# A change to a kernel

A Trainium2 kernel in raw Bass for eight cores. Each change is traced through the code before it is run; then its result is given, and at the end why.

## The inputs

From the reference program:

~~~python
D_MODEL = 1024
BATCH = 8
SEQ = 2048
DEPTH = 2
DEC_BATCH = 128
DEC_SEQ = 1
PAST_LEN = 16384
N_META = 16
POOL_WIDTH = D_MODEL // 2
POOL_WINDOWS = (2, 4, 8, 16)
POOL_GROUPS = len(POOL_WINDOWS)
POOL_GROUP_IN = POOL_WIDTH // POOL_GROUPS
POOL_GROUP_OUT = D_MODEL // POOL_GROUPS
POOL_HIST = max(POOL_WINDOWS) - 1
SSM_WIDTH = D_MODEL // 2
SSM_GROUP_CH = 16
SSM_GROUPS = SSM_WIDTH // SSM_GROUP_CH
SSM_STATE = 64
D_FF = 2816
CONV_W = 3
RMS_EPS = 1e-6
DT_MIN = 1e-3
DT_MAX = 1e-1
IN_COLS = POOL_WIDTH + SSM_WIDTH + 2 * D_MODEL
def setup_inputs(seed: int = 0) -> dict:
    key = jax.random.key(seed)
    ks = jax.random.split(key, 32)
    f32 = jnp.float32
    nrm = lambda k, shape, s: jax.random.normal(k, shape, f32) * s
    n_idx = jnp.arange(SSM_STATE, dtype=f32)
    return {
        "x_prompt": nrm(ks[0], (BATCH, SEQ, D_MODEL), 1.0),
        "x_sample": nrm(ks[1], (DEC_BATCH, DEC_SEQ, D_MODEL), 1.0),
        "state_pool": nrm(ks[2], (DEPTH, DEC_BATCH, POOL_HIST, POOL_WIDTH), 1.0),
        "state_ssm_re": nrm(ks[3], (DEPTH, DEC_BATCH, SSM_GROUPS, SSM_STATE), 0.5),
        "state_ssm_im": nrm(ks[4], (DEPTH, DEC_BATCH, SSM_GROUPS, SSM_STATE), 0.5),
        "state_conv": nrm(ks[5], (DEPTH, DEC_BATCH, CONV_W - 1, D_FF), 1.0),
        "meta_tokens": nrm(ks[6], (N_META, D_MODEL), 1.0),
        "norm1_g": 1.0 + nrm(ks[7], (DEPTH, D_MODEL), 0.01),
        "w_in": nrm(ks[8], (DEPTH, D_MODEL, IN_COLS), D_MODEL ** -0.5),
        "pool_w": nrm(ks[9], (DEPTH, POOL_GROUPS, POOL_GROUP_IN, POOL_GROUP_OUT), POOL_GROUP_IN ** -0.5),
        "pool_scale": 1.0 + nrm(ks[10], (DEPTH, D_MODEL), 0.1),
        "ssm_A_re": -0.5 + nrm(ks[11], (DEPTH, SSM_GROUPS, SSM_STATE), 0.01),
        "ssm_A_im": math.pi * n_idx + nrm(ks[12], (DEPTH, SSM_GROUPS, SSM_STATE), 0.01),
        "ssm_log_dt": jax.random.uniform(ks[13], (DEPTH, SSM_GROUPS), f32,
                                         math.log(DT_MIN), math.log(DT_MAX)),
        "ssm_B_re": nrm(ks[14], (DEPTH, SSM_GROUPS, SSM_STATE, SSM_GROUP_CH), SSM_GROUP_CH ** -0.5),
        "ssm_B_im": nrm(ks[15], (DEPTH, SSM_GROUPS, SSM_STATE, SSM_GROUP_CH), SSM_GROUP_CH ** -0.5),
        "ssm_C_re": nrm(ks[16], (DEPTH, SSM_GROUPS, SSM_GROUP_CH, SSM_STATE), SSM_STATE ** -0.5),
        "ssm_C_im": nrm(ks[17], (DEPTH, SSM_GROUPS, SSM_GROUP_CH, SSM_STATE), SSM_STATE ** -0.5),
        "ssm_D": nrm(ks[18], (DEPTH, SSM_WIDTH), 1.0),
        "w_glu": nrm(ks[19], (DEPTH, SSM_WIDTH, 2 * D_MODEL), SSM_WIDTH ** -0.5),
        "w_out": nrm(ks[20], (DEPTH, D_MODEL, D_MODEL), D_MODEL ** -0.5),
        "norm2_g": 1.0 + nrm(ks[21], (DEPTH, D_MODEL), 0.01),
        "w_up": nrm(ks[22], (DEPTH, D_MODEL, 2 * D_FF), D_MODEL ** -0.5),
        "conv_w": nrm(ks[23], (DEPTH, CONV_W, D_FF), CONV_W ** -0.5),
        "conv_b": nrm(ks[24], (DEPTH, D_FF), 0.02),
        "w_down": nrm(ks[25], (DEPTH, D_FF, D_MODEL), D_FF ** -0.5),
        "norm_f_g": 1.0 + nrm(ks[26], (D_MODEL,), 0.01),
    }
~~~

## The kernel

This version passes the check below. Parts that the changes do not touch are left out, as marked.

~~~python
import numpy as np
from contextlib import ExitStack
import concourse.bass as bass
import concourse.mybir as mybir
from concourse.bass_utils import run_bass_kernel_spmd
F32 = mybir.dt.float32
BF16 = mybir.dt.bfloat16
I32 = mybir.dt.int32
ALU = mybir.AluOpType
AF = mybir.ActivationFunctionType
AX = mybir.AxisListType
NCORES = 8
D = 1024
KT = 8
L = 2
DFF = 2816
FT = 22
NMETA = 16
SEQ = 2048
NPR = NMETA + SEQ
NSM = 16
NTOK = NPR + NSM
NBLK = 3
NU = NBLK * L
CH = 86
TBP = CH * 8
TWO_PI = float(2.0 * np.pi)
NK = 19
KLIST = [0, 1, 2, 3, 4, 5, 6, 7, 8, -8, -7, 7, 6, 5, 4, 3, 2, 1, 0]
V_N1, V_N2, V_NF, V_PSC, V_SSD, V_CW, V_CB, V_END = 0, 16, 32, 40, 56, 64, 196, 240
NTM = TBP + NSM
CB = CH + NSM
WT = 4 + 8 + 4 + FT
class Alloc:
    def __init__(self, nc):
        self.nc = nc
        self.base = (nc.sbuf_base + 63) // 64 * 64
        self.top = nc.sbuf_top
        self.cur = self.base
        self.off = {}
    def size(self, shape, dt):
        n = 1
        for s in shape[1:]:
            n *= s
        return (n * (2 if dt == BF16 else 4) + 63) // 64 * 64
    def new(self, name, shape, dt=F32):
        self.off[name] = self.cur
        self.cur += self.size(shape, dt)
        assert self.cur <= self.top, ("SBUF overflow", name, self.cur, self.top)
        return self.nc.alloc_sbuf_tensor_at(name, shape, dt, offset=self.off[name])
    def at(self, name, shape, dt, off):
        end = off + self.size(shape, dt)
        assert end <= self.top, ("SBUF overflow", name, end, self.top)
        self.off[name] = off
        return self.nc.alloc_sbuf_tensor_at(name, shape, dt, offset=off), end
def halves(nt):
    h = nt // 2
    return [(0, h), (h, nt - h)]
def tokens(b):
    return TBP + (NSM if b == NBLK - 1 else 0)
def build_program():
    nc = bass.Bass("TRN2", target_bir_lowering=False)
    def dram_in(n, s):
        return nc.dram_tensor(n, list(s), F32, kind="ExternalInput").ap()
    def dram_out(n, s):
        return nc.dram_tensor(n, list(s), F32, kind="ExternalOutput").ap()
# ... lines 67 to 93 left out
    o_cp = dram_out("o_cp", [128, L, FT, 2])
    o_csn = dram_out("o_csn", [128, L, FT, 16])
    o_csh = dram_out("o_csh", [L, 16, 1, DFF])
    scr1 = nc.dram_tensor("scr1", [512, 8, 102], BF16, kind="Internal").ap()
    scr2 = nc.dram_tensor("scr2", [512, 8, 102], BF16, kind="Internal").ap()
    A = Alloc(nc)
    xT = A.new("xT", [128, KT, NTM])
    hT = A.new("hT", [128, KT, NTM], BF16)
    rstd = A.new("rstd", [128, NTM])
    vecs = A.new("vecs", [128, V_END])
    ident = A.new("ident", [128, 128])
# ... lines 105 to 115 left out
    hinit = A.new("hinit", [128, 2, 16])
    tini = A.new("tini", [128, 2, 16])
    uhist = A.new("uhist", [128, L, 4, 16])
    ghist = A.new("ghist", [128, L, FT, 2])
    fpad = A.new("fpad", [128, 1])
    wW = [A.new("wW%d" % i, [128, KT, 256], BF16) for i in range(3)]
    zone = A.cur
# ... lines 123 to 132 left out
    Hp = A.new("Hp", [128, 2, 2, 16, CB], BF16)
# ... lines 134 to 152 left out
    mg, o_ = A.at("mg", [128, KT, NTM], BF16, A.off["usT"])
    assert o_ <= A.off["Gt"]
    a_ff, cur = A.at("a_ff", [128, FT, NTM], BF16, zone)
    gS, cbf, gcb, vS, wD = [], [], [], [], []
    for part, name, cols in ((gS, "gS", 2 + NTM), (cbf, "cb", NTM), (gcb, "gc", NTM), (vS, "vS", NTM)):
        for i in range(2):
            t, cur = A.at(name + str(i), [128, cols], F32, cur)
            part.append(t)
    for i in range(2):
        t, cur = A.at("wD%d" % i, [128, FT, 128], BF16, cur)
        wD.append(t)
    stcs, cur = A.at("stcs", [128, FT, 16, 2], F32, cur)
    yT, _ = A.at("yT", [128, KT, NTM], F32, zone)
    sA, sB, sC = [], [], []
    cur = zone
    for l in range(L):
        t, cur = A.at("sA%d" % l, [128, 3, 16], F32, cur)
        sA.append(t)
        t, cur = A.at("sB%d" % l, [128, 2, 16, 16], F32, cur)
        sB.append(t)
        t, cur = A.at("sC%d" % l, [128, 2, 16, 16], F32, cur)
        sC.append(t)
    kk, cur = A.at("kk", [128, 16, NK], F32, cur)
    cc, cur = A.at("cc", [128, 16, CH], F32, cur)
    t16 = []
    for i in range(12):
        t, cur = A.at("t16_%d" % i, [128, 16], F32, cur)
# ... lines 180 to 182 left out
        t, cur = A.at("pk%d" % i, [128, 16, NK], F32, cur)
        pk.append(t)
    pki, cur = A.at("pki", [128, 16, NK], I32, cur)
    PWr, cur = A.at("PWr", [128, 16, NK], F32, cur)
    PWi, cur = A.at("PWi", [128, 16, NK], F32, cur)
    bbr, cur = A.at("bbr", [128, 16, 16], F32, cur)
    bbi, cur = A.at("bbi", [128, 16, 16], F32, cur)
    BTr, cur = A.at("BTr", [128, 16, 128], F32, cur)
    BTi, cur = A.at("BTi", [128, 16, 128], F32, cur)
    Ccr, cur = A.at("Ccr", [128, 16, 128], F32, cur)
    Cci, cur = A.at("Cci", [128, 16, 128], F32, cur)
    RCr, cur = A.at("RCr", [128, 16, 128], F32, cur)
    RCn = Ccr
    Z1, cur = A.at("Z1", [128, 16, 128], F32, cur)
    Z2, cur = A.at("Z2", [128, 16, 128], F32, cur)
# ... lines 198 to 204 left out
    banks = [nc.alloc_psum_tensor("pb%d" % i, [128, 512], F32) for i in range(8)]
    def V(c0):
        return vecs[:, c0:c0 + 1]
    es = ExitStack()
    def sem(n):
        return es.enter_context(nc.semaphore(n))
# ... lines 211 to 214 left out
    s_out = sem("out_stored")
    s_ohs = sem("hs_new_stored")
    s_psn = sem("usn_stored")
    s_csn = [sem("g_sample_stored%d" % i) for i in range(2)]
    s_y = [sem("y_stored%d" % i) for i in range(2)]
    s_w = [sem("wW_landed%d" % i) for i in range(3)]
    s_wg = [sem("wG_landed%d" % i) for i in range(2)]
# ... lines 222 to 230 left out
    s_init = sem("dve_init")
    s_dc = sem("dve_chain")
# ... lines 233 to 244 left out
    s_hT = sem("dve_hT")
# ... lines 246 to 266 left out
    s_po = sem("pe_out")
    s_xo = sem("dve_x_out")
    s_pg = sem("pe_up")
    s_gh = sem("dve_ghist_in")
    s_g = sem("act_g_out")
    s_v = sem("act_v_out")
    s_cb = sem("act_cb")
    s_cc = sem("dve_conv")
    s_gc = sem("act_gelu")
    s_af = sem("dve_aff")
# ... lines 277 to 281 left out
    def phase_mix(u):
        return 1 + 2 * u + u // L
    def phase_ffn(u):
        return phase_mix(u) + 1
    def phase_fin(b):
        return phase_ffn(L * b + L - 1) + 1
    def w_done(i):
        u, k = divmod(i, WT)
        if k < 4:
            return s_pu, 16 * u + 4 * (k + 1)
        if k < 12:
            return s_pm, 80 * u + 10 * (k - 3)
        if k < 16:
            return s_po, 16 * u + 4 * (k - 11)
        return s_pg, 4 * FT * u + 4 * (k - 15)
# ... lines 297 to 302 left out
    def norm_r(b, l, second):
        return 5 * b + 2 * l + second
    def sp_program(e):
# ... lines 306 to 317 left out
        n_out = 0
# ... lines 319 to 325 left out
        for b in range(NBLK):
            last = b == NBLK - 1
            cb = CB if last else CH
            for l in range(L):
                u = L * b + l
                for t in range(4):
# ... lines 332 to 337 left out
                    for s in range(8):
                        e.dma_start(out=U8[16 * s:16 * s + 16, 8 * t:8 * t + 8, 0:cb],
                                    in_=v1[:, 8 * t:8 * t + 8, s, 0:cb]).then_inc(s_u8[t], 16)
                if last:
                    e.wait_ge(s_up, 8 * (u + 1))
                    e.dma_start(out=hsT[:], in_=stp_d[:, l]).then_inc(s_hst, 16)
                    e.wait_ge(s_hpe, 2 * (l + 1))
                    e.dma_start(out=o_hp[:, l], in_=Hend[:, l]).then_inc(s_out, 16)
                    n_out += 16
                    e.dma_start(out=h0s[:], in_=sth_d[:, l]).then_inc(s_h0, 16)
                    e.wait_ge(s_hsn, l + 1)
                    e.dma_start(out=o_hs[:, l], in_=hs_new[:]).then_inc(s_ohs, 16)
                    for g in range(4):
                        e.wait_ge(s_uh, 4 * l + g + 1)
                        e.dma_start(out=o_pp[:, l, g, :], in_=uhist[:, l, g, 1:16]).then_inc(s_out, 16)
                        n_out += 16
                    for g in range(4):
# ... lines 355 to 357 left out
                for j in range(8):
                    e.dma_start(out=v2[:, :, j, 0:cb], in_=Y8[16 * j:16 * j + 16, :, 0:cb]).then_inc(s_scr2, 16)
                e.wait_ge(s_scr2, 128 * (u + 1))
                for t in range(4):
                    e.dma_start(out=ysT[:, t, :, 0:cb], in_=scr2[t * 128:(t + 1) * 128, :, 0:cb]).then_inc(s_ysl[t], 16)
                if last:
                    e.wait_ge(s_fence, phase_mix(u) + 1)
                    e.dma_start(out=stcs[:], in_=stc_d[:, l]).then_inc(s_stc, 16)
                    for j in range(FT):
                        e.wait_ge(s_cc, FT * u + j + 1)
                        e.wait_ge(s_g, 2 * (FT * u + j + 1))
                        e.dma_start(out=o_csn[:, l, j, :], in_=gS[j % 2][:, 2 + TBP:2 + TBP + NSM]).then_inc(s_csn[j % 2], 16)
                        e.dma_start(out=o_cp[:, l, j, :], in_=ghist[:, l, j, :]).then_inc(s_out, 16)
                        n_out += 16
            if not last:
                nt2 = tokens(b + 1)
                for m in range(KT):
# ... lines 375 to 378 left out
                    e.dma_start(out=xT[:, m, 0:nt2],
                                in_=x_tT[m * 128:(m + 1) * 128, (b + 1) * TBP:(b + 1) * TBP + nt2]).then_inc(s_x, 16)
            nt = tokens(b)
            for m in range(KT):
                e.wait_ge(s_yf, 8 * b + m + 1)
                e.dma_start(out=y_allT[m * 128:(m + 1) * 128, b * TBP:b * TBP + nt], in_=ysg[m % 2][:, 0:nt]).then_inc(s_y[m % 2], 16)
        e.wait_ge(s_out, n_out)
        e.wait_ge(s_ohs, 16 * L)
        e.wait_ge(s_psn, 64 * L)
        for i in range(2):
            e.wait_ge(s_csn[i], 16 * L * FT // 2)
        e.wait_ge(s_y[0], 64 * NBLK)
        e.wait_ge(s_y[1], 64 * NBLK)
    def pool_program(e):
        def load_w(i):
            u, k = divmod(i, WT)
            l = u % L
            if i >= 3:
                e.wait_ge(*w_done(i - 3))
            t, s = wW[i % 3], s_w[i % 3]
            vin = w_in[l].rearrange("(kt p) c -> p kt c", p=128)
            if k < 4:
                c0 = (2, 3, 0, 1)[k] * 256
                e.dma_start(out=t[:], in_=vin[:, :, c0:c0 + 256]).then_inc(s, 16)
            elif k < 12:
                m = k - 4
                e.dma_start(out=t[:, :, 0:128], in_=vin[:, :, 1024 + m * 128:1152 + m * 128]).then_inc(s, 16)
                e.dma_start(out=t[:, :, 128:256], in_=vin[:, :, 2048 + m * 128:2176 + m * 128]).then_inc(s, 16)
            elif k < 16:
                m = 2 * (k - 12)
                e.dma_start(out=t[:], in_=w_out[l].rearrange("(kt p) c -> p kt c", p=128)[:, :, m * 128:m * 128 + 256]).then_inc(s, 16)
            else:
                j = k - 16
                vup = w_up[l].rearrange("(kt p) c -> p kt c", p=128)
                e.dma_start(out=t[:, :, 0:128], in_=vup[:, :, j * 128:(j + 1) * 128]).then_inc(s, 16)
                e.dma_start(out=t[:, :, 128:256], in_=vup[:, :, DFF + j * 128:DFF + (j + 1) * 128]).then_inc(s, 16)
        def load_g(u, m):
            if m >= 2:
                e.wait_ge(s_pm, 80 * u + 10 * (m - 1))
            v = w_glu[u % L].rearrange("(kt p) c -> p kt c", p=128)
            e.dma_start(out=wG[m % 2][:, :, 0:128], in_=v[:, :, m * 128:(m + 1) * 128]).then_inc(s_wg[m % 2], 16)
            e.dma_start(out=wG[m % 2][:, :, 128:256], in_=v[:, :, 1024 + m * 128:1152 + m * 128]).then_inc(s_wg[m % 2], 16)
        def load_d(u, m):
            if m >= 2:
                e.wait_ge(s_pd, 16 * u + 2 * (m - 1))
            v = w_down[u % L].rearrange("(kt p) c -> p kt c", p=128)
            e.dma_start(out=wD[m % 2][:], in_=v[:, :, m * 128:(m + 1) * 128]).then_inc(s_wd[m % 2], 16)
        for i in range(3):
            load_w(i)
        for u in range(NU):
            i0 = u * WT
            e.wait_ge(s_fence, phase_mix(u))
            e.dma_start(out=wP[:], in_=pool_w[u % L].rearrange("g p c -> p g c")).then_inc(s_wp, 16)
            load_g(u, 0)
            load_g(u, 1)
            for k in range(WT):
                if k == 16:
                    e.wait_ge(s_fence, phase_ffn(u))
                    load_d(u, 0)
                    load_d(u, 1)
                if i0 + k + 3 < NU * WT:
                    load_w(i0 + k + 3)
                if 4 <= k < 10:
                    load_g(u, k - 2)
            for m in range(2, 8):
                load_d(u, m)
    def pe_program(e):
        freed = [None] * 8
        at = [0]
        def bank(s, n):
            i = at[0] % 8
            at[0] += 1
            if freed[i] is not None:
                e.wait_ge(*freed[i])
            freed[i] = (s, n)
            return banks[i]
# ... lines 455 to 473 left out
        def stats(r, hv):
            for hi, (c0, n) in enumerate(hv):
                pt = bank(s_rt, 2 * r + hi + 1)
                e.wait_ge(s_sqa, 12 * r + 6 * hi + 6)
                e.wait_ge(s_sqd, 4 * r + 2 * hi + 2)
                for m in range(KT):
                    ins = e.matmul(pt[:, 0:n], lhsT=ones[:], rhs=sq[:, m, c0:c0 + n], start=m == 0, stop=m == KT - 1)
                ins.then_inc(s_pst, 1)
        for b in range(NBLK):
# ... lines 483 to 485 left out
            for l in range(L):
# ... lines 487 to 489 left out
                for cg in range(4):
# ... lines 491 to 493 left out
                    for ci in range(2):
                        for hi, (c0, n) in enumerate(hv):
                            z = 4 * (cg % 2) + 2 * ci + hi
                            pt = bank(s_us if cg < 2 else s_up, 8 * u + z + 1)
                            for k in range(KT):
                                if cg == 0 and ci == 0:
                                    e.wait_ge(s_hT, 16 * q1 + 8 * hi + k + 1)
                                ins = e.matmul(pt[:, 0:n], lhsT=wt[:, k, ci * 128:(ci + 1) * 128], rhs=hT[:, k, c0:c0 + n],
                                               start=k == 0, stop=k == KT - 1)
                            ins.then_inc(s_pu, 1)
                for q in range(8):
# ... lines 505 to 528 left out
                for m in range(KT):
# ... lines 530 to 533 left out
                    for hi, (c0, n) in enumerate(hv):
                        z = 16 * u + 2 * m + hi
                        sl = slice(c0, c0 + n)
                        p_gp = bank(s_sg, 3 * z + 1)
                        for k in range(KT):
                            ins = e.matmul(p_gp[:, 0:n], lhsT=wt[:, k, 0:128], rhs=hT[:, k, sl], start=k == 0, stop=k == KT - 1)
                        ins.then_inc(s_pm, 1)
                        p_gs = bank(s_sg, 3 * z + 2)
                        for k in range(KT):
                            ins = e.matmul(p_gs[:, 0:n], lhsT=wt[:, k, 128:256], rhs=hT[:, k, sl], start=k == 0, stop=k == KT - 1)
                        ins.then_inc(s_pm, 1)
                        p_yp = bank(s_mz, 2 * z + 1)
                        e.wait_ge(s_dT, 4 * u + m // 2 + 1)
# ... lines 547 to 569 left out
                for j in range(FT):
                    i = u * WT + 16 + j
                    wt = wW[i % 3]
                    e.wait_ge(s_w[i % 3], w_landed[i])
                    for hi, (c0, n) in enumerate(hv):
                        z = 2 * (FT * u + j) + hi
                        p_g = bank(s_g, z + 1)
                        for k in range(KT):
                            if j == 0:
                                e.wait_ge(s_hT, 16 * q2 + 8 * hi + k + 1)
                            ins = e.matmul(p_g[:, 0:n], lhsT=wt[:, k, 0:128], rhs=hT[:, k, c0:c0 + n], start=k == 0, stop=k == KT - 1)
                        ins.then_inc(s_pg, 1)
                        p_v = bank(s_v, z + 1)
                        for k in range(KT):
                            ins = e.matmul(p_v[:, 0:n], lhsT=wt[:, k, 128:256], rhs=hT[:, k, c0:c0 + n], start=k == 0, stop=k == KT - 1)
                        ins.then_inc(s_pg, 1)
                for m in range(KT):
                    wt = wD[m % 2]
                    e.wait_ge(s_wd[m % 2], 64 * u + 16 * (m // 2 + 1))
                    for hi, (c0, n) in enumerate(hv):
                        pt = bank(s_xd, 16 * u + 2 * m + hi + 1)
                        for k in range(FT):
                            if m == 0 and hi == 0 and k in (0, FT - 2):
                                e.wait_ge(s_af, FT * u + (FT - 2 if k == 0 else FT))
                            ins = e.matmul(pt[:, 0:n], lhsT=wt[:, k, :], rhs=a_ff[:, k, c0:c0 + n], start=k == 0, stop=k == FT - 1)
                        ins.then_inc(s_pd, 1)
            stats(5 * b + 4, hv)
    def act_program(e):
        for l in range(L):
            d0, a0 = 7 * l, 10 * l
            e.wait_ge(s_setl[l], 48)
            e.activation(out=t16[0][:], in_=sA[l][:, 2, :], func=AF.Exp).then_inc(s_sa, 1)
            e.wait_ge(s_sd, d0 + 1)
            e.activation(out=pk[0][:], in_=pk[0][:], func=AF.Exp).then_inc(s_sa, 1)
            e.wait_ge(s_sd, d0 + 2)
            e.activation(out=pk[3][:], in_=pk[2][:], func=AF.Sin, scale=TWO_PI).then_inc(s_sa, 1)
            e.wait_ge(s_sd, d0 + 3)
            e.activation(out=pk[4][:], in_=pk[5][:], func=AF.Sin, scale=TWO_PI).then_inc(s_sa, 1)
            e.wait_ge(s_sd, d0 + 4)
            e.activation(out=Ei[l][:], in_=Ei[l][:], func=AF.Sin, scale=TWO_PI).then_inc(s_sa, 1)
            e.wait_ge(s_sd, d0 + 5)
            e.activation(out=Er[l][:], in_=Er[l][:], func=AF.Sin, scale=TWO_PI).then_inc(s_sa, 1)
            e.wait_ge(s_sd, d0 + 6)
            e.copy(out=Cout[l][:, :, 0, :], in_=Ccr[:]).then_inc(s_sa, 1)
            e.wait_ge(s_sd, d0 + 7)
            e.copy(out=RCbr[0:64, :, 0, :], in_=RCr[0:64])
            e.copy(out=RCbr[64:128, :, 1, :], in_=RCr[64:128]).then_inc(s_sa, 1)
            e.copy(out=BTrb[:], in_=BTr[:]).then_inc(s_sa, 1)
            e.copy(out=BTib[:], in_=BTi[:]).then_inc(s_sa, 1)
            for ri in range(2):
                for q in range(4):
# ... lines 621 to 624 left out
        at = [16 * L]
        def bank(n=1):
            i = at[0] % 8
            at[0] += n
            return banks[i]
        def squares(r, hv, src):
            if r >= 1:
                e.wait_ge(s_pst, 2 * r)
            for hi, (c0, n) in enumerate(hv):
                for m in range(KT):
                    if m % 4 != 3:
                        e.activation(out=sq[:, m, c0:c0 + n], in_=src[:, m, c0:c0 + n], func=AF.Square).then_inc(s_sqa, 1)
        def roots(r, hv):
            for hi, (c0, n) in enumerate(hv):
                e.wait_ge(s_pst, 2 * r + hi + 1)
                e.activation(out=rt[:, c0:c0 + n], in_=bank()[:, 0:n], func=AF.Sqrt, scale=1.0 / D, bias=epsb[:]).then_inc(s_rt, 1)
        for b in range(NBLK):
# ... lines 642 to 645 left out
            for l in range(L):
# ... lines 647 to 672 left out
                for q in range(8):
                    pt = bank()
                    e.wait_ge(s_pt, 8 * u + q + 1)
                    if q == 0:
                        e.wait_ge(s_hp, 2 * u + 2)
                    e.copy(out=Y8[:, 4 * q:4 * q + 4, 0:cb], in_=pt[:].rearrange("p (g c) -> p g c", g=4)[:, :, 0:cb]).then_inc(s_y8, 1)
                for t in range(4):
                    e.wait_ge(s_yst, 4 * u + t + 1)
# ... lines 681 to 687 left out
                for m in range(KT):
                    for hi, (c0, n) in enumerate(hv):
# ... lines 690 to 693 left out
                        e.wait_ge(s_pm, 5 * z + 1)
                        e.activation(out=sg[hi][:, 0, 0:n], in_=p_gp[:, 0:n], func=AF.Sigmoid).then_inc(s_sg, 1)
                        e.wait_ge(s_pm, 5 * z + 2)
                        e.activation(out=sg[hi][:, 1, 0:n], in_=p_gs[:, 0:n], func=AF.Sigmoid).then_inc(s_sg, 1)
                        e.wait_ge(s_pm, 5 * z + 5)
                        e.activation(out=sg[hi][:, 2, 0:n], in_=p_z2[:, 0:n], func=AF.Sigmoid).then_inc(s_sg, 1)
                bank(16)
                e.wait_ge(s_fence, phase_ffn(u))
                squares(norm_r(b, l, 1), hv, xT)
                roots(norm_r(b, l, 1), hv)
                for j in range(FT):
                    f = FT * u + j
                    gs_, vs_, cb_, gc_ = gS[j % 2], vS[j % 2], cbf[j % 2], gcb[j % 2]
                    if j >= 2:
                        e.wait_ge(s_cc, f - 1)
                        e.wait_ge(s_af, f - 1)
                        if last:
                            e.wait_ge(s_csn[j % 2], 16 * (l * FT // 2 + j // 2))
                    for hi, (c0, n) in enumerate(hv):
                        z = 2 * f + hi
                        p_g, p_v = bank(), bank()
                        e.wait_ge(s_pg, 2 * z + 1)
                        e.copy(out=gs_[:, 2 + c0:2 + c0 + n], in_=p_g[:, 0:n]).then_inc(s_g, 1)
                        e.wait_ge(s_pg, 2 * z + 2)
                        e.copy(out=vs_[:, c0:c0 + n], in_=p_v[:, 0:n]).then_inc(s_v, 1)
                    e.wait_ge(s_gh, f + 1)
                    e.wait_ge(s_g, 2 * f + 2)
                    e.activation(out=cb_[:, 0:TBP], in_=gs_[:, 0:TBP], func=AF.Identity,
                                 scale=V(V_CW + l * 3 * FT + j), bias=V(V_CB + l * FT + j)).then_inc(s_cb, 1)
                    e.wait_ge(s_cc, f + 1)
                    e.activation(out=gc_[:, 0:nt], in_=cb_[:, 0:nt], func=AF.Gelu_apprx_tanh).then_inc(s_gc, 1)
                bank(16)
            e.wait_ge(s_fence, phase_fin(b))
            for m in range(1, KT, 2):
                e.copy(out=yT[:, m, 0:nt], in_=xT[:, m, 0:nt]).then_inc(s_ya, 1)
            r = 5 * b + 4
            e.wait_ge(s_pst, 2 * r)
# ... lines 731 to 734 left out
    def dve_program(e):
        chain = [0]
        def tick():
            chain[0] += 1
            return chain[0]
        def tt(out, a, c, op):
            return e.tensor_tensor(out=out, in0=a, in1=c, op=op)
        e.memset(ones[:], 1.0).then_inc(s_init, 1)
        e.memset(epsb[:], 1e-6).then_inc(s_init, 1)
        e.memset(Hend[:], 0.0).then_inc(s_init, 1)
        e.memset(uhist[:], 0.0).then_inc(s_init, 1)
        e.memset(ghist[:], 0.0).then_inc(s_init, 1)
        e.memset(hinit[:], 0.0).then_inc(s_init, 1)
        e.wait_ge(s_const, 64)
        e.wait_ge(s_kc, 32)
        for l in range(L):
# ... lines 751 to 753 left out
            def bc(t):
                return t[:].unsqueeze(2).to_broadcast([128, 16, NK])
            e.wait_ge(s_setl[l], 48)
            e.tensor_scalar(out=lid[:], in0=sA[l][:, 1, :], scalar1=1.0 / TWO_PI, scalar2=None, op0=ALU.mult).then_inc(s_dc, 1)
            n_lid = tick()
            e.wait_ge(s_sa, a0 + 1)
# ... lines 760 to 773 left out
            tt(pk[2][:], pk[1][:], pk[2][:], ALU.subtract).then_inc(s_sd, 1)
            e.tensor_scalar(out=pk[4][:], in0=pk[1][:], scalar1=0.25, scalar2=None, op0=ALU.add).then_inc(s_dc, 1)
            e.wait_ge(s_dc, tick())
            e.tensor_copy(out=pki[:], in_=pk[4][:]).then_inc(s_dc, 1)
# ... lines 778 to 839 left out
            def b16(t):
                return t[:].unsqueeze(2).to_broadcast([128, 16, 16])
# ... lines 842 to 855 left out
            def v4(t):
                return t[:].rearrange("p g (k q) -> p g k q", k=8)
            def vb(ap):
                return ap.unsqueeze(2).to_broadcast([128, 16, 8, 16])
            def pb_(ap):
                return ap.unsqueeze(3).to_broadcast([128, 16, 8, 16])
            def cmul(outr, outi, vr, vi, pr, pi):
                tt(v4(Z1), vb(vr), pb_(pr), ALU.mult).then_inc(s_dc, 1)
                tick()
                tt(v4(Z2), vb(vi), pb_(pi), ALU.mult).then_inc(s_dc, 1)
                e.wait_ge(s_dc, tick())
                tt(outr[:], Z1[:], Z2[:], ALU.subtract).then_inc(s_dc, 1)
                e.wait_ge(s_dc, tick())
                tt(v4(Z1), vb(vr), pb_(pi), ALU.mult).then_inc(s_dc, 1)
                tick()
                tt(v4(Z2), vb(vi), pb_(pr), ALU.mult).then_inc(s_dc, 1)
                e.wait_ge(s_dc, tick())
# ... lines 873 to 911 left out
        at = [16 * L]
        def bank(n=1):
            i = at[0] % 8
            at[0] += n
            return banks[i]
        def squares(r, hv, src):
            for hi, (c0, n) in enumerate(hv):
                for m in range(3, KT, 4):
                    tt(sq[:, m, c0:c0 + n], src[:, m, c0:c0 + n], src[:, m, c0:c0 + n], ALU.mult).then_inc(s_sqd, 1)
        def recips(r, hi, c0, n):
            e.wait_ge(s_rt, 2 * r + hi + 1)
            e.reciprocal(out=rstd[:, c0:c0 + n], in_=rt[:, c0:c0 + n]).then_inc(s_dc, 1)
            return tick()
        def norm(r, gcol, hv):
            squares(r, hv, xT)
            bank(2)
            for hi, (c0, n) in enumerate(hv):
                e.wait_ge(s_dc, recips(r, hi, c0, n))
                for m in range(KT):
                    e.scalar_tensor_tensor(out=hT[:, m, c0:c0 + n], in0=xT[:, m, c0:c0 + n], scalar=V(gcol + m),
                                           in1=rstd[:, c0:c0 + n], op0=ALU.mult, op1=ALU.mult).then_inc(s_hT, 1)
        for b in range(NBLK):
            last = b == NBLK - 1
# ... lines 935 to 937 left out
            for l in range(L):
# ... lines 939 to 947 left out
                for g in range(4):
                    for hi, (c0, n) in enumerate(hv):
                        pt = bank()
                        e.wait_ge(s_pu, 16 * u + 8 + 2 * g + hi + 1)
                        e.tensor_copy(out=upT[:, g, 16 + c0:16 + c0 + n], in_=pt[:, 0:n]).then_inc(s_up, 1)
                R8, e1r, e1i = sm[:, 0, :], sm[:, 1, :], sm[:, 2, :]
                Hr, Hi_ = Hend[:, l, 0, :], Hend[:, l, 1, :]
# ... lines 955 to 1033 left out
                    def bb(ap):
                        return ap.unsqueeze(2).to_broadcast([128, 16, 16])
# ... lines 1036 to 1105 left out
                for m in range(KT):
                    for hi, (c0, n) in enumerate(hv):
# ... lines 1108 to 1121 left out
                        e.wait_ge(s_dc, tick())
                        tt(mg[:, m, c0:c0 + n], g0, g2, ALU.add).then_inc(s_mg, 1)
                for m in range(KT):
                    for hi, (c0, n) in enumerate(hv):
                        pt = bank()
                        z = 16 * u + 2 * m + hi + 1
                        e.wait_ge(s_po, z)
                        tt(xT[:, m, c0:c0 + n], xT[:, m, c0:c0 + n], pt[:, 0:n], ALU.add).then_inc(s_xo, 1)
                if last:
                    e.wait_ge(s_ohs, 16 * (l + 1))
                    e.wait_ge(s_psn, 64 * (l + 1))
                e.wait_ge(s_xo, 16 * (u + 1))
                e.memset(fpad[:], 0.0).then_inc(s_fence, 1)
                norm(norm_r(b, l, 1), V_N2 + l * 8, hv)
                bank(4 * FT)
                if last:
                    e.wait_ge(s_stc, 16 * (l + 1))
                for j in range(FT):
                    f = FT * u + j
                    gs_, vs_, cb_, gc_ = gS[j % 2], vS[j % 2], cbf[j % 2], gcb[j % 2]
                    cw = [V(V_CW + (l * 3 + k) * FT + j) for k in range(3)]
                    bias = V(V_CB + l * FT + j)
                    if u >= L or j >= 2:
                        e.wait_ge(s_cc, f if j < 2 else f - 1)
                    e.tensor_copy(out=gs_[:, 0:2], in_=ghist[:, l, j, :]).then_inc(s_gh, 1)
                    e.wait_ge(s_gh, f + 1)
                    e.wait_ge(s_g, 2 * f + 2)
                    e.wait_ge(s_cb, f + 1)
                    e.scalar_tensor_tensor(out=cb_[:, 0:TBP], in0=gs_[:, 1:1 + TBP], scalar=cw[1], in1=cb_[:, 0:TBP],
                                           op0=ALU.mult, op1=ALU.add).then_inc(s_dc, 1)
                    e.wait_ge(s_dc, tick())
                    e.scalar_tensor_tensor(out=cb_[:, 0:TBP], in0=gs_[:, 2:2 + TBP], scalar=cw[2], in1=cb_[:, 0:TBP],
                                           op0=ALU.mult, op1=ALU.add)
                    if last:
                        cs = cb_[:, TBP:TBP + NSM]
                        e.tensor_scalar(out=cs, in0=stcs[:, j, :, 0], scalar1=cw[0], scalar2=bias, op0=ALU.mult, op1=ALU.add).then_inc(s_dc, 1)
                        e.wait_ge(s_dc, tick())
                        e.scalar_tensor_tensor(out=cs, in0=stcs[:, j, :, 1], scalar=cw[1], in1=cs, op0=ALU.mult, op1=ALU.add).then_inc(s_dc, 1)
                        e.wait_ge(s_dc, tick())
                        e.scalar_tensor_tensor(out=cs, in0=gs_[:, 2 + TBP:2 + TBP + NSM], scalar=cw[2], in1=cs, op0=ALU.mult, op1=ALU.add)
                    e.tensor_copy(out=ghist[:, l, j, :], in_=gs_[:, TBP:TBP + 2]).then_inc(s_cc, 1)
                    e.wait_ge(s_gc, f + 1)
                    e.wait_ge(s_v, 2 * f + 2)
                    tt(a_ff[:, j, 0:nt], gc_[:, 0:nt], vs_[:, 0:nt], ALU.mult).then_inc(s_af, 1)
                for m in range(KT):
                    for hi, (c0, n) in enumerate(hv):
                        pt = bank()
                        z = 16 * u + 2 * m + hi + 1
                        e.wait_ge(s_pd, z)
                        tt(xT[:, m, c0:c0 + n], xT[:, m, c0:c0 + n], pt[:, 0:n], ALU.add).then_inc(s_xd, 1)
                if last:
                    e.wait_ge(s_csn[0], 8 * (l + 1) * FT)
                    e.wait_ge(s_csn[1], 8 * (l + 1) * FT)
                e.wait_ge(s_xd, 16 * (u + 1))
                e.memset(fpad[:], 0.0).then_inc(s_fence, 1)
            for m in range(0, KT, 2):
                e.tensor_copy(out=yT[:, m, 0:nt], in_=xT[:, m, 0:nt]).then_inc(s_yd, 1)
            r = 5 * b + 4
            e.wait_ge(s_ya, 4 * b + 4)
# ... lines 1181 to 1205 left out
    def fm(v, ntile):
        v = np.asarray(v, f32)
        lead = v.shape[:-1]
        return np.ascontiguousarray(np.moveaxis(v.reshape(lead + (ntile, 128)), -1, 0))
# ... lines 1210 to 1218 left out
    def gl(a):
        a = np.asarray(a, f32)
        rest = a.shape[3:]
        a = a.reshape((L, 16, 2, 64) + rest)
        a = np.moveaxis(a, (2, 3), (0, 1))
        return np.ascontiguousarray(a.reshape((128, L, 16) + rest))
# ... lines 1225 to 1240 left out
_PROG = None
# ... lines 1242 to 1286 left out
def kernel(**inp):
    global _PROG
    f32 = np.float32
    if _PROG is None:
        _PROG = build_program()
# ... lines 1292 to 1294 left out
    P = [assemble_core(r) for r in res.results]
# ... lines 1296 to 1303 left out
~~~

## The check

Each version is built for the chip and then run in the instruction-level simulator with its race detector on. The run must end, and the outputs must be finite and agree with the reference within bounds. A version can fail by a data race, a semaphore race, a deadlock, NaN or inf, wrong values, a read of memory that it has not written, or a refusal by the build. The simulator fills memory that was never written with NaN and refuses most reads of bytes that still belong to an earlier tile. The race detector takes semaphore waits and drains, with what follows from them, as order. Queue order serves between TensorE's matmuls and transposes, except in the row-tile case below; on another engine it does not order a compute instruction's write after an earlier compute instruction's read, whatever the distance. It also counts as data races, when nothing orders them, two engines on one PSUM bank and 32-partition quadrant, reads included; two matmuls from different row tiles of one tiling mode into one bank and quadrant; and two Pool instructions in which different Q7 cores both read or both write the same 16 partitions, the cores being counted from each operand's start partition. A wait on an engine's compute instruction covers its earlier compute instructions. Most reads of SBUF or PSUM bytes last written under another tensor's name are refused, padding included.

## Change 1, to the kernel above

~~~diff
--- before.py
+++ after.py
@@ -98,7 +98,8 @@
     scr2 = nc.dram_tensor("scr2", [512, 8, 102], BF16, kind="Internal").ap()
     A = Alloc(nc)
     xT = A.new("xT", [128, KT, NTM])
-    hT = A.new("hT", [128, KT, NTM], BF16)
+    hT = A.new("hT", [128, KT, 2 + NTM], BF16)
+    htail = A.new("htail", [128, L, KT, 2], BF16)
     rstd = A.new("rstd", [128, NTM])
     vecs = A.new("vecs", [128, V_END])
     ident = A.new("ident", [128, 128])
@@ -116,7 +117,6 @@
     hinit = A.new("hinit", [128, 2, 16])
     tini = A.new("tini", [128, 2, 16])
     uhist = A.new("uhist", [128, L, 4, 16])
-    ghist = A.new("ghist", [128, L, FT, 2])
     fpad = A.new("fpad", [128, 1])
     wW = [A.new("wW%d" % i, [128, KT, 256], BF16) for i in range(3)]
     zone = A.cur
@@ -153,11 +153,15 @@
     mg, o_ = A.at("mg", [128, KT, NTM], BF16, A.off["usT"])
     assert o_ <= A.off["Gt"]
     a_ff, cur = A.at("a_ff", [128, FT, NTM], BF16, zone)
-    gS, cbf, gcb, vS, wD = [], [], [], [], []
-    for part, name, cols in ((gS, "gS", 2 + NTM), (cbf, "cb", NTM), (gcb, "gc", NTM), (vS, "vS", NTM)):
-        for i in range(2):
-            t, cur = A.at(name + str(i), [128, cols], F32, cur)
-            part.append(t)
+    cbf, gcb, wD = [], [], []
+    for i in range(4):
+        t, cur = A.at("cb%d" % i, [128, NTM // 2], F32, cur)
+        cbf.append(t)
+    for i in range(4):
+        t, cur = A.at("gc%d" % i, [128, NTM // 2], F32, cur)
+        gcb.append(t)
+    gsn, cur = A.at("gsn", [128, FT, 2 + NSM], F32, cur)
+    cur = max(cur, A.off["Hp"])
     for i in range(2):
         t, cur = A.at("wD%d" % i, [128, FT, 128], BF16, cur)
         wD.append(t)
@@ -215,7 +219,7 @@
     s_out = sem("out_stored")
     s_ohs = sem("hs_new_stored")
     s_psn = sem("usn_stored")
-    s_csn = [sem("g_sample_stored%d" % i) for i in range(2)]
+    s_csn = sem("gsn_stored")
     s_y = [sem("y_stored%d" % i) for i in range(2)]
     s_w = [sem("wW_landed%d" % i) for i in range(3)]
     s_wg = [sem("wG_landed%d" % i) for i in range(2)]
@@ -267,9 +271,8 @@
     s_po = sem("pe_out")
     s_xo = sem("dve_x_out")
     s_pg = sem("pe_up")
-    s_gh = sem("dve_ghist_in")
-    s_g = sem("act_g_out")
-    s_v = sem("act_v_out")
+    s_hh = sem("dve_h_halo")
+    s_g = sem("act_gsn")
     s_cb = sem("act_cb")
     s_cc = sem("dve_conv")
     s_gc = sem("act_gelu")
@@ -363,12 +366,9 @@
                 if last:
                     e.wait_ge(s_fence, phase_mix(u) + 1)
                     e.dma_start(out=stcs[:], in_=stc_d[:, l]).then_inc(s_stc, 16)
-                    for j in range(FT):
-                        e.wait_ge(s_cc, FT * u + j + 1)
-                        e.wait_ge(s_g, 2 * (FT * u + j + 1))
-                        e.dma_start(out=o_csn[:, l, j, :], in_=gS[j % 2][:, 2 + TBP:2 + TBP + NSM]).then_inc(s_csn[j % 2], 16)
-                        e.dma_start(out=o_cp[:, l, j, :], in_=ghist[:, l, j, :]).then_inc(s_out, 16)
-                        n_out += 16
+                    e.wait_ge(s_g, FT * (l + 1))
+                    e.dma_start(out=o_csn[:, l], in_=gsn[:, :, 2:2 + NSM]).then_inc(s_csn, 16)
+                    e.dma_start(out=o_cp[:, l], in_=gsn[:, :, 0:2]).then_inc(s_csn, 16)
             if not last:
                 nt2 = tokens(b + 1)
                 for m in range(KT):
@@ -385,8 +385,7 @@
         e.wait_ge(s_out, n_out)
         e.wait_ge(s_ohs, 16 * L)
         e.wait_ge(s_psn, 64 * L)
-        for i in range(2):
-            e.wait_ge(s_csn[i], 16 * L * FT // 2)
+        e.wait_ge(s_csn, 32 * L)
         e.wait_ge(s_y[0], 64 * NBLK)
         e.wait_ge(s_y[1], 64 * NBLK)
     def pool_program(e):
@@ -498,7 +497,7 @@
                             for k in range(KT):
                                 if cg == 0 and ci == 0:
                                     e.wait_ge(s_hT, 16 * q1 + 8 * hi + k + 1)
-                                ins = e.matmul(pt[:, 0:n], lhsT=wt[:, k, ci * 128:(ci + 1) * 128], rhs=hT[:, k, c0:c0 + n],
+                                ins = e.matmul(pt[:, 0:n], lhsT=wt[:, k, ci * 128:(ci + 1) * 128], rhs=hT[:, k, 2 + c0:2 + c0 + n],
                                                start=k == 0, stop=k == KT - 1)
                             ins.then_inc(s_pu, 1)
                 for q in range(8):
@@ -534,13 +533,14 @@
                     for hi, (c0, n) in enumerate(hv):
                         z = 16 * u + 2 * m + hi
                         sl = slice(c0, c0 + n)
+                        hsl = slice(2 + c0, 2 + c0 + n)
                         p_gp = bank(s_sg, 3 * z + 1)
                         for k in range(KT):
-                            ins = e.matmul(p_gp[:, 0:n], lhsT=wt[:, k, 0:128], rhs=hT[:, k, sl], start=k == 0, stop=k == KT - 1)
+                            ins = e.matmul(p_gp[:, 0:n], lhsT=wt[:, k, 0:128], rhs=hT[:, k, hsl], start=k == 0, stop=k == KT - 1)
                         ins.then_inc(s_pm, 1)
                         p_gs = bank(s_sg, 3 * z + 2)
                         for k in range(KT):
-                            ins = e.matmul(p_gs[:, 0:n], lhsT=wt[:, k, 128:256], rhs=hT[:, k, sl], start=k == 0, stop=k == KT - 1)
+                            ins = e.matmul(p_gs[:, 0:n], lhsT=wt[:, k, 128:256], rhs=hT[:, k, hsl], start=k == 0, stop=k == KT - 1)
                         ins.then_inc(s_pm, 1)
                         p_yp = bank(s_mz, 2 * z + 1)
                         e.wait_ge(s_dT, 4 * u + m // 2 + 1)
@@ -573,15 +573,17 @@
                     e.wait_ge(s_w[i % 3], w_landed[i])
                     for hi, (c0, n) in enumerate(hv):
                         z = 2 * (FT * u + j) + hi
-                        p_g = bank(s_g, z + 1)
+                        p_g = bank(s_cc, z + 1)
                         for k in range(KT):
                             if j == 0:
                                 e.wait_ge(s_hT, 16 * q2 + 8 * hi + k + 1)
-                            ins = e.matmul(p_g[:, 0:n], lhsT=wt[:, k, 0:128], rhs=hT[:, k, c0:c0 + n], start=k == 0, stop=k == KT - 1)
+                            if j == 0 and k == 0 and hi == 0:
+                                e.wait_ge(s_hh, 2 * u + 1)
+                            ins = e.matmul(p_g[:, 0:2 + n], lhsT=wt[:, k, 0:128], rhs=hT[:, k, c0:c0 + 2 + n], start=k == 0, stop=k == KT - 1)
                         ins.then_inc(s_pg, 1)
-                        p_v = bank(s_v, z + 1)
+                        p_v = bank(s_af, z + 1)
                         for k in range(KT):
-                            ins = e.matmul(p_v[:, 0:n], lhsT=wt[:, k, 128:256], rhs=hT[:, k, c0:c0 + n], start=k == 0, stop=k == KT - 1)
+                            ins = e.matmul(p_v[:, 0:n], lhsT=wt[:, k, 128:256], rhs=hT[:, k, 2 + c0:2 + c0 + n], start=k == 0, stop=k == KT - 1)
                         ins.then_inc(s_pg, 1)
                 for m in range(KT):
                     wt = wD[m % 2]
@@ -590,7 +592,7 @@
                         pt = bank(s_xd, 16 * u + 2 * m + hi + 1)
                         for k in range(FT):
                             if m == 0 and hi == 0 and k in (0, FT - 2):
-                                e.wait_ge(s_af, FT * u + (FT - 2 if k == 0 else FT))
+                                e.wait_ge(s_af, 2 * FT * u + 2 * (FT - 2 if k == 0 else FT))
                             ins = e.matmul(pt[:, 0:n], lhsT=wt[:, k, :], rhs=a_ff[:, k, c0:c0 + n], start=k == 0, stop=k == FT - 1)
                         ins.then_inc(s_pd, 1)
             stats(5 * b + 4, hv)
@@ -701,27 +703,28 @@
                 e.wait_ge(s_fence, phase_ffn(u))
                 squares(norm_r(b, l, 1), hv, xT)
                 roots(norm_r(b, l, 1), hv)
+                def gelu(f, n):
+                    e.wait_ge(s_cc, f + 1)
+                    if f >= 4:
+                        e.wait_ge(s_af, f - 3)
+                    e.activation(out=gcb[f % 4][:, 0:n], in_=cbf[f % 4][:, 0:n], func=AF.Gelu_apprx_tanh).then_inc(s_gc, 1)
                 for j in range(FT):
-                    f = FT * u + j
-                    gs_, vs_, cb_, gc_ = gS[j % 2], vS[j % 2], cbf[j % 2], gcb[j % 2]
-                    if j >= 2:
-                        e.wait_ge(s_cc, f - 1)
-                        e.wait_ge(s_af, f - 1)
-                        if last:
-                            e.wait_ge(s_csn[j % 2], 16 * (l * FT // 2 + j // 2))
                     for hi, (c0, n) in enumerate(hv):
-                        z = 2 * f + hi
-                        p_g, p_v = bank(), bank()
-                        e.wait_ge(s_pg, 2 * z + 1)
-                        e.copy(out=gs_[:, 2 + c0:2 + c0 + n], in_=p_g[:, 0:n]).then_inc(s_g, 1)
-                        e.wait_ge(s_pg, 2 * z + 2)
-                        e.copy(out=vs_[:, c0:c0 + n], in_=p_v[:, 0:n]).then_inc(s_v, 1)
-                    e.wait_ge(s_gh, f + 1)
-                    e.wait_ge(s_g, 2 * f + 2)
-                    e.activation(out=cb_[:, 0:TBP], in_=gs_[:, 0:TBP], func=AF.Identity,
-                                 scale=V(V_CW + l * 3 * FT + j), bias=V(V_CB + l * FT + j)).then_inc(s_cb, 1)
-                    e.wait_ge(s_cc, f + 1)
-                    e.activation(out=gc_[:, 0:nt], in_=cb_[:, 0:nt], func=AF.Gelu_apprx_tanh).then_inc(s_gc, 1)
+                        f = 2 * (FT * u + j) + hi
+                        npr = n - NSM if (last and hi == 1) else n
+                        p_g = bank(2)
+                        e.wait_ge(s_pg, 2 * f + 1)
+                        if f >= 4:
+                            e.wait_ge(s_gc, f - 3)
+                        e.activation(out=cbf[f % 4][:, 0:npr], in_=p_g[:, 0:npr], func=AF.Identity,
+                                     scale=V(V_CW + l * 3 * FT + j), bias=V(V_CB + l * FT + j)).then_inc(s_cb, 1)
+                        if npr < n:
+                            if j == 0 and l > 0:
+                                e.wait_ge(s_csn, 32 * l)
+                            e.copy(out=gsn[:, j, :], in_=p_g[:, npr:n + 2]).then_inc(s_g, 1)
+                        if f > 2 * FT * u:
+                            gelu(f - 1, hv[(f - 1) % 2][1])
+                gelu(2 * FT * (u + 1) - 1, hv[1][1])
                 bank(16)
             e.wait_ge(s_fence, phase_fin(b))
             for m in range(1, KT, 2):
@@ -743,7 +746,7 @@
         e.memset(epsb[:], 1e-6).then_inc(s_init, 1)
         e.memset(Hend[:], 0.0).then_inc(s_init, 1)
         e.memset(uhist[:], 0.0).then_inc(s_init, 1)
-        e.memset(ghist[:], 0.0).then_inc(s_init, 1)
+        e.memset(htail[:], 0.0).then_inc(s_init, 1)
         e.memset(hinit[:], 0.0).then_inc(s_init, 1)
         e.wait_ge(s_const, 64)
         e.wait_ge(s_kc, 32)
@@ -928,7 +931,7 @@
             for hi, (c0, n) in enumerate(hv):
                 e.wait_ge(s_dc, recips(r, hi, c0, n))
                 for m in range(KT):
-                    e.scalar_tensor_tensor(out=hT[:, m, c0:c0 + n], in0=xT[:, m, c0:c0 + n], scalar=V(gcol + m),
+                    e.scalar_tensor_tensor(out=hT[:, m, 2 + c0:2 + c0 + n], in0=xT[:, m, c0:c0 + n], scalar=V(gcol + m),
                                            in1=rstd[:, c0:c0 + n], op0=ALU.mult, op1=ALU.mult).then_inc(s_hT, 1)
         for b in range(NBLK):
             last = b == NBLK - 1
@@ -1133,36 +1136,46 @@
                 e.wait_ge(s_xo, 16 * (u + 1))
                 e.memset(fpad[:], 0.0).then_inc(s_fence, 1)
                 norm(norm_r(b, l, 1), V_N2 + l * 8, hv)
-                bank(4 * FT)
+                e.tensor_copy(out=hT[:, :, 0:2], in_=htail[:, l]).then_inc(s_hh, 1)
+                e.wait_ge(s_hh, 2 * u + 1)
+                e.wait_ge(s_hT, 32 * u + 32)
+                e.tensor_copy(out=htail[:, l], in_=hT[:, :, TBP:TBP + 2]).then_inc(s_hh, 1)
                 if last:
                     e.wait_ge(s_stc, 16 * (l + 1))
+                def product(f, p_v):
+                    j = f // 2 - FT * u
+                    c0, n = hv[f % 2]
+                    e.wait_ge(s_gc, f + 1)
+                    e.wait_ge(s_pg, 2 * f + 2)
+                    tt(a_ff[:, j, c0:c0 + n], gcb[f % 4][:, 0:n], p_v[:, 0:n], ALU.mult).then_inc(s_af, 1)
+                before = None
                 for j in range(FT):
-                    f = FT * u + j
-                    gs_, vs_, cb_, gc_ = gS[j % 2], vS[j % 2], cbf[j % 2], gcb[j % 2]
-                    cw = [V(V_CW + (l * 3 + k) * FT + j) for k in range(3)]
-                    bias = V(V_CB + l * FT + j)
-                    if u >= L or j >= 2:
-                        e.wait_ge(s_cc, f if j < 2 else f - 1)
-                    e.tensor_copy(out=gs_[:, 0:2], in_=ghist[:, l, j, :]).then_inc(s_gh, 1)
-                    e.wait_ge(s_gh, f + 1)
-                    e.wait_ge(s_g, 2 * f + 2)
-                    e.wait_ge(s_cb, f + 1)
-                    e.scalar_tensor_tensor(out=cb_[:, 0:TBP], in0=gs_[:, 1:1 + TBP], scalar=cw[1], in1=cb_[:, 0:TBP],
-                                           op0=ALU.mult, op1=ALU.add).then_inc(s_dc, 1)
-                    e.wait_ge(s_dc, tick())
-                    e.scalar_tensor_tensor(out=cb_[:, 0:TBP], in0=gs_[:, 2:2 + TBP], scalar=cw[2], in1=cb_[:, 0:TBP],
-                                           op0=ALU.mult, op1=ALU.add)
-                    if last:
-                        cs = cb_[:, TBP:TBP + NSM]
-                        e.tensor_scalar(out=cs, in0=stcs[:, j, :, 0], scalar1=cw[0], scalar2=bias, op0=ALU.mult, op1=ALU.add).then_inc(s_dc, 1)
+                    for hi, (c0, n) in enumerate(hv):
+                        f = 2 * (FT * u + j) + hi
+                        npr = n - NSM if (last and hi == 1) else n
+                        p_g, p_v = bank(), bank()
+                        cb_ = cbf[f % 4]
+                        cw = [V(V_CW + (l * 3 + k) * FT + j) for k in range(3)]
+                        if npr < n:
+                            cs = cb_[:, npr:n]
+                            e.tensor_scalar(out=cs, in0=stcs[:, j, :, 0], scalar1=cw[0], scalar2=V(V_CB + l * FT + j),
+                                            op0=ALU.mult, op1=ALU.add).then_inc(s_dc, 1)
+                            e.wait_ge(s_dc, tick())
+                            e.scalar_tensor_tensor(out=cs, in0=stcs[:, j, :, 1], scalar=cw[1], in1=cs, op0=ALU.mult, op1=ALU.add).then_inc(s_dc, 1)
+                            tick()
+                        e.wait_ge(s_cb, f + 1)
+                        e.scalar_tensor_tensor(out=cb_[:, 0:npr], in0=p_g[:, 1:1 + npr], scalar=cw[1], in1=cb_[:, 0:npr],
+                                               op0=ALU.mult, op1=ALU.add).then_inc(s_dc, 1)
                         e.wait_ge(s_dc, tick())
-                        e.scalar_tensor_tensor(out=cs, in0=stcs[:, j, :, 1], scalar=cw[1], in1=cs, op0=ALU.mult, op1=ALU.add).then_inc(s_dc, 1)
-                        e.wait_ge(s_dc, tick())
-                        e.scalar_tensor_tensor(out=cs, in0=gs_[:, 2 + TBP:2 + TBP + NSM], scalar=cw[2], in1=cs, op0=ALU.mult, op1=ALU.add)
-                    e.tensor_copy(out=ghist[:, l, j, :], in_=gs_[:, TBP:TBP + 2]).then_inc(s_cc, 1)
-                    e.wait_ge(s_gc, f + 1)
-                    e.wait_ge(s_v, 2 * f + 2)
-                    tt(a_ff[:, j, 0:nt], gc_[:, 0:nt], vs_[:, 0:nt], ALU.mult).then_inc(s_af, 1)
+                        if npr < n:
+                            e.wait_ge(s_g, FT * l + j + 1)
+                            e.scalar_tensor_tensor(out=cs, in0=p_g[:, 2 + npr:2 + n], scalar=cw[2], in1=cs, op0=ALU.mult, op1=ALU.add)
+                        e.scalar_tensor_tensor(out=cb_[:, 0:npr], in0=p_g[:, 2:2 + npr], scalar=cw[2], in1=cb_[:, 0:npr],
+                                               op0=ALU.mult, op1=ALU.add).then_inc(s_cc, 1)
+                        if before is not None:
+                            product(*before)
+                        before = (f, p_v)
+                product(*before)
                 for m in range(KT):
                     for hi, (c0, n) in enumerate(hv):
                         pt = bank()
@@ -1170,8 +1183,7 @@
                         e.wait_ge(s_pd, z)
                         tt(xT[:, m, c0:c0 + n], xT[:, m, c0:c0 + n], pt[:, 0:n], ALU.add).then_inc(s_xd, 1)
                 if last:
-                    e.wait_ge(s_csn[0], 8 * (l + 1) * FT)
-                    e.wait_ge(s_csn[1], 8 * (l + 1) * FT)
+                    e.wait_ge(s_csn, 32 * (l + 1))
                 e.wait_ge(s_xd, 16 * (u + 1))
                 e.memset(fpad[:], 0.0).then_inc(s_fence, 1)
             for m in range(0, KT, 2):
~~~

### Trace

1. The hunks in order.
   - `hT` becomes `2 + NTM` wide. `htail` [128, L, 8, 2] bf16 is added and `ghist` removed.
   - `gS` and `vS` are gone. `cb` and `gc` become four half-width buffers each. `gsn` is added, and `wD` starts at or above `Hp`.
   - `s_csn` becomes one semaphore, `s_hh` replaces `s_gh`, `s_g` is reused, and `s_v` is gone.
   - SP does two stores per layer from `gsn`, and its end wait is `32 * L`.
   - PE mix matmuls read `hT` shifted by 2. The up matmul writes `2 + n` columns, with frees on `s_cc` and `s_af`. The down wait is doubled.
   - ACT writes conv tap 0 from PSUM, copies `gsn`, and runs a gelu one step behind.
   - DVE clears `htail`, shifts the norm, copies the halo, runs taps 1 and 2 from PSUM, and multiplies straight from `p_v`.

2. Shapes. TBP = 688 and NTM = 704. Halves are (0,344),(344,344), or (0,352),(352,352) in the last block. An up matmul writes at most 354 fp32, 1416 bytes, inside one 2 KiB bank. Its second half reads `hT` columns 352..705, and `hT` has 706. In the last block `npr` = 336 for hi = 1. Columns 336..353 of `p_g` are tokens 686, 687 and the 16 samples, exactly the 18 columns of `gsn`. The indices agree.

3. Space. The FFN head is a_ff 30976 + cb 5632 + gc 5632 + gsn 1600 = 43840 bytes, against 53632 before. `hT` grows by 64 allocated bytes, `htail` takes 64, and `ghist` gives back 384 or less. `wD` and `stcs` take 14080 bytes from `max(cur, A.off["Hp"])`, while `Hp` itself is 13056. The lines around `Hp` are left out, so the total cannot be formed; nothing printed points to an overflow.

4. Halo. Does PE read `hT[:, :, 0:2]` before it is written? `e.wait_ge(s_hh, 2 * u + 1)` stands before the first up matmul, and DVE's first copy makes that value. For u = 0 it copies the memset zeros, whose g is zero, as the old `ghist` was. The second copy waits `s_hh` 2u+1, so the read of `htail` precedes its overwrite, and `s_hT` 32u+32, which is two norms of 16 per unit. At u = 0 that is 32. It takes columns 688, 689, which are tokens 686, 687. Later DVE waits on `s_dc` cover this copy before the next norm rewrites `hT`. The previous unit's up matmuls are behind `s_pd`. Closed.

5. Bank counters. PE takes two banks per (j, hi), ACT advances with `bank(2)`, and DVE with `bank(), bank()`. All give 88 per unit, equal to the removed `bank(4 * FT)` on DVE. The free of `p_g` is `s_cc` z+1. That increment sits on the last DVE tap, which comes after the `s_cb` wait and, in the sample half, the `s_g` wait. `p_v` is freed by the product on `s_af`. Thus PE cannot overwrite a bank still being read.

6. Rotation by four. At f = 4, ACT waits `s_gc` 1 before rewriting cb0; that gelu itself waited `s_cc` 1. `gelu(4)` waits `s_af` 1 before rewriting gc0. Could DVE's early write to `cs` hit a gelu still reading that buffer? At trip f, DVE has run product(f-2), which waited `s_gc` f-1, so gelu(f-4) is done. No conflict.

7. Progress. At f = 0, ACT writes tap 0 and DVE takes taps 1 and 2 to `s_cc` 1. At f = 1, ACT does its tap and then gelu(0); DVE finishes f = 1 and product(0). PE needs `s_cc` f-3 for the bank eight back, long met. After the loop `gelu(2 * FT * (u + 1) - 1, ...)` and `product(*before)` drain. The down waits for u = 0 are 40 and 44 of 44 products. No cycle appears.

8. Semaphores and stores. `s_g` rises only in the last block, 22 per layer; SP waits 22 then 44. The two stores raise `s_csn` by 32. For l = 1, ACT waits 32 before rewriting `gsn`, and DVE waits 32 and 64 before the fence. Values are unambiguous.

9. Operands. `scalar_tensor_tensor` has one PSUM input, `p_g`, and `cb_` in SBUF; the product has `p_v` and `gcb`. The PSUM page of the Trainium skill permits one PSUM tensor input, so these are legal. The taps on `cb_` are separated by `s_dc` waits, and `cs` by the same chain.

10. Two engines on one bank. ACT and DVE now both read `p_g`, so each pair needs an order. In a non-sample half there is only ACT's Identity, and DVE waits `s_cb` f+1. In the sample half, ACT issues
    `e.activation(out=cbf[f % 4][:, 0:npr], in_=p_g[:, 0:npr], ...).then_inc(s_cb, 1)`
    and then
    `e.copy(out=gsn[:, j, :], in_=p_g[:, npr:n + 2]).then_inc(s_g, 1)`.
    DVE does `e.wait_ge(s_cb, f + 1)` and then reads `in0=p_g[:, 1:1 + npr]` for tap 1. Its `e.wait_ge(s_g, FT * l + j + 1)` comes only after that tap and after `e.wait_ge(s_dc, tick())`.
    Does anything else order the copy with tap 1? `s_cb` fires at the end of Identity, before the copy. The copy has at most the `s_csn` wait in front of it, none on DVE's tap. So nothing does.

11. First occurrence: b = 2, l = 0, u = 4, j = 0, hi = 1, f = 2·88 + 1 = 177. DVE waits `s_cb` 178 while ACT moves straight to the copy of columns 336..353. Tap 1 reads columns 1..336 of the same bank on all 128 partitions. The PSUM page says two different engines on one bank and quadrant collide, reads with reads and disjoint columns included. The same pair recurs for every j in both layers of the last block.

12. Weighing. Halo, counters, rotation, stores and progress close. The left-out sections of SP and ACT do not touch the pair in step 10. The unordered pair holds on every schedule, and by timing the two reads both start as Identity ends. The forecast is a data race: a PSUM bank conflict between ACT's `gsn` copy and DVE's tap 1.

Verdict before the run: it fails with a data race (chance of passing: 6 in 100).

### Result

The version failed with a data race.

~~~text
PsumBankConflict: PSUM bank conflict (core 0): DVE READ(pb2) and the earlier Activation READ(pb2) both use PSUM bank 2, partitions 0-31, and nothing orders them: the earlier instruction is Activation instruction #932 and engine DVE is only synchronized with Activation instructions through #931.
Prior Instruction I-2834 : ACT TensorCopy out=[dt.float32@gsn_112_set:[[396, 128], [1, 18]]] in=[dt.float32@pb2_set+336:[[512, 128], [1, 18]]]  update:S[act_gsn]++1
Current Instruction I-7711 : DVE TensorScalarPtr out=[dt.float32@cb1_105_set:[[352, 128], [1, 336]]] in=[dt.float32@pb2_set+1:[[512, 128], [1, 336]], dt.float32@vecs_47_set+86:[[240, 128], [1, 1]], dt.float32@cb1_105_set:[[352, 128], [1, 336]]] op0=AluOpType.mult reverse0=False op1=AluOpType.add reverse1=False apply_transpose=False is_tensor_scalar_addr=False is_scalar_tensor_tensor=True is_tensor_tensor_scan=False negate_second_output=False  update:S[dve_chain]++1
~~~

## Trying a fix

Steps 10 and 11 found this. The prior instruction is Activation #932, the `gsn` copy from pb2+336; the current one is DVE's tap 1 from pb2+1, synchronized through #931, the Identity. In the sample half, the `s_g` wait must precede tap 1.

~~~diff
--- before.py
+++ after.py
@@ -1165,9 +1165,10 @@
                             tick()
                         e.wait_ge(s_cb, f + 1)
+                        if npr < n:
+                            e.wait_ge(s_g, FT * l + j + 1)
                         e.scalar_tensor_tensor(out=cb_[:, 0:npr], in0=p_g[:, 1:1 + npr], scalar=cw[1], in1=cb_[:, 0:npr],
                                                op0=ALU.mult, op1=ALU.add).then_inc(s_dc, 1)
                         e.wait_ge(s_dc, tick())
                         if npr < n:
-                            e.wait_ge(s_g, FT * l + j + 1)
                             e.scalar_tensor_tensor(out=cs, in0=p_g[:, 2 + npr:2 + n], scalar=cw[2], in1=cs, op0=ALU.mult, op1=ALU.add)
                         e.scalar_tensor_tensor(out=cb_[:, 0:npr], in0=p_g[:, 2:2 + npr], scalar=cw[2], in1=cb_[:, 0:npr],
~~~

`FT * l + j + 1` is the count raised by this half's copy, so all three DVE reads of `p_g` now follow both ACT reads. The copy stands before `gelu(f - 1)` and needs nothing from this trip of DVE; for l = 1 its `s_csn` wait rests on stores already released, so no cycle arises. Counts and space stay as they were. What remains is a second fault in or behind left-out lines. Chance of passing: 88 in 100.

The patched version passed the check.

The run confirms that ordering the `gsn` copy before tap 1 removes the reported conflict and that no other fault stops the check; the patched version was not run on a chip. The patch cures the fault. It gives up only the overlap of tap 1 with that copy in the sample halves, an overlap on one bank that the rule forbids. No other place needs mending in the printed lines of the change.

## Why change 1 failed

Two engines may not touch one PSUM bank and quadrant unordered, reads and disjoint columns included, by the stated check and the Trainium skill's PSUM page. Before the change only ACT read the up banks; DVE took its taps from `gS` in SBUF. That page reports that simultaneous ScalarE and VectorE reads raise `PSUM_COLLISION` and mostly return wrong data, so a chip would be harmed whenever the two overlap.

The trace in hindsight. Steps 10 and 11 decided it, and the run of the patched version bears them out.

The sizes in step 3 hold on a recount. For `gsn`, 22 × 18 × 4 = 1584 bytes, padded to 1600, is right for the allocation, so the sum 43840 holds. The old buffers were 2 × 2880 for `gS` and 6 × 2816, which with 30976 gives 53632, so that holds too.

Step 3 rested on left-out lines for the space total; the build and the patched version settle that doubt. The patched version's pass bears out the halo, bank counters, rotation and stores in the simulator only.

To carry over. When a change makes two engines access one PSUM bank in the same 32-partition quadrant, check that every pair of their accesses is ordered, in one direction or the other. A wait for the instruction whose data is needed does not cover a later access by the same engine.
